# A change to a kernel

A Trainium2 kernel in Tile. Each change is traced through the code before it is run; then its result is given, and at the end why.

## The inputs

From the reference program:

~~~python
D_MODEL = 1024
BATCH = 1
SEQ = 256
DEPTH = 2
N_MIXERS = 2
N_POOL_LAYERS = (DEPTH + 1) // 2
N_DN_LAYERS = DEPTH // 2
RMS_EPS = 1e-6
POOL_WINDOWS = (2, 4, 8, 16)
POOL_GROUPS = len(POOL_WINDOWS)
POOL_GROUP_DIM = D_MODEL // POOL_GROUPS
DN_HEAD_DIM = 128
DN_HEADS = D_MODEL // DN_HEAD_DIM
DN_KEY_DIM = DN_HEADS * DN_HEAD_DIM
DN_CONV = 4
DN_CHUNK = 64
DN_IN_DIM = 4 * DN_KEY_DIM + 2 * DN_HEADS
DENSE_FF = 2816
N_EXPERTS = 8
TOP_K = 2
EXPERT_FF = 3584
DEPTH_2 = 1
MEM_LEN = 256
HD = 64
SB_HEADS = 8
FOX_HEADS = 8
MEM_HEADS = 4
MEM_HD = 128
D_SB = SB_HEADS * HD
D_FOX = FOX_HEADS * HD
D_MEM = MEM_HEADS * MEM_HD
N_BRANCH = 3
D_FF = 4 * D_MODEL
BLOCK_Q = 128
EPS = 1e-6
NEG_INF = -1e30
SPLITS = (D_SB, D_SB, D_SB, D_FOX, D_FOX, D_FOX, FOX_HEADS, D_MEM, N_BRANCH * D_MODEL)
D_IN = sum(SPLITS)
_drawn_inputs = setup_inputs
def setup_inputs(seed=0):
    out = dict(first_inputs(seed))
    for name, value in second_inputs(seed + 1).items():
        if name != "x":
            out[name + "_2"] = value
    return out
def setup_inputs(seed=0):
    import zlib
    import numpy as np
    out = dict(_drawn_inputs(seed))
    spreads = {}
    factors = {'g_mix_norm_2': 5.423,
     'g_mem_norm_2': 8.0,
     'g_fox_q_2': 8.0,
     'g_fox_k_2': 8.0,
     'g_mem_q_2': 8.0,
     'g_mem_k_2': 8.0,
     'g_mlp_norm_2': 9.36}
    for name, (base, spread) in spreads.items():
        noise = np.random.default_rng([zlib.crc32(name.encode()), seed]).standard_normal(out[name].shape)
        drawn = base * np.exp(spread * noise) if base else spread * noise
        out[name] = __import__('jax').numpy.asarray(drawn.astype(out[name].dtype))
    for name, factor in factors.items():
        out[name] = (out[name] * factor).astype(out[name].dtype)
    return out
~~~

## The kernel

This version passes the check below. Parts that the changes do not touch are left out, as marked.

~~~python
import math
from contextlib import ExitStack, contextmanager, nullcontext
import numpy as np
import concourse.bass as bass
import concourse.tile as tile
from concourse import mybir
from concourse._compat import with_exitstack
F32 = mybir.dt.float32
F32R = mybir.dt.float32r
BF16 = mybir.dt.bfloat16
I32 = mybir.dt.int32
AF = mybir.ActivationFunctionType
OP = mybir.AluOpType
AX = mybir.AxisListType
PSUM = bass.MemoryType.PSUM
D = 1024
NT = 256
KD = D // 128
FF0 = 2816
FF1 = 4096
NE = 8
FE = 3584
FFC = (1024, 1024, 1024, 512)
# ... lines 24 to 29 stand in the diff
NEG = -1.0e30
HD = 64
OFF_SBQ, OFF_SBK, OFF_SBV = 0, 512, 1024
OFF_FQ, OFF_FK, OFF_FV = 1536, 2048, 2560
OFF_FL, OFF_MQ, OFF_GT = 3072, 3080, 3592
def tblk(name, c0, k=KD, w=128):
    return (name, "t", c0, k, w)
def nrow(name, r0, c0, w, k=1):
    return (name, "n", r0, c0, w, k)
def ffn_units(pairs, up_units, down):
    out = []
    for i in range(pairs + 1):
        if i < pairs:
            out += up_units(i)
        if i:
            out += [nrow(down, 2 * (i - 1) + r, 0, D) for r in range(2)]
    return out
def plan_first():
    u = [nrow("pool_w_in", k, 0, D) for k in range(KD)]
    u += [("pool_w_group", "g", g) for g in range(4)]
# ... lines 50 to 57 stand in the diff
    for p in range(4):
        for part in range(2, 4):
            u += [tblk("dn_w_in", part * 1024 + (2 * p + r) * 128) for r in range(2)]
    u += [nrow("dn_w_out", k, 0, D) for k in range(KD)]
    return u
def plan_moe():
# ... lines 64 to 72 stand in the diff
    return u + last
def plan_second():
    w = "w_in_2"
    u = [tblk(w, OFF_FL, KD, 8)]
    def nat(c0):
        return [nrow(w, j, c0, 512, 2) for j in range(0, KD, 2)]
# ... lines 79 to 87 left out
    for c0 in (OFF_FQ, OFF_FK, OFF_FV, OFF_MQ):
        u += nat(c0)
# ... lines 90 to 92 left out
    u += [nrow("w_out_2", k, 0, D) for k in range(KD)]
# ... lines 94 to 100 left out
    if kind == "n":
        return u[4] * u[5]
    if kind == "g":
        return 512
    return u[5]
def pack_tiles(units, cap, first=()):
# ... lines 107 to 113 stand in the diff
        n += c
    tiles.append((cur, n))
    return tiles
def lay_unit(inp, u):
    w = inp[u[0]][0]
    kind = u[1]
    if kind == "t":
        _, _, c0, k, n = u
        return w[:k * 128, c0:c0 + n].reshape(k, 128, n).transpose(1, 0, 2).reshape(128, k * n)
    if kind == "n":
        _, _, r0, c0, n, k = u
        return w[r0 * 128:(r0 + k) * 128, c0:c0 + n].reshape(k, 128, n).transpose(1, 0, 2).reshape(128, k * n)
    if kind == "g":
        return w[u[2]].reshape(2, 128, 256).transpose(1, 0, 2).reshape(128, 512)
    _, _, e, r, c0, n = u
    return w[e, r * 128:(r + 1) * 128, c0:c0 + n]
def lay_stream(inp, units, cap, first=()):
    tiles = pack_tiles(units, cap, first)
    out = np.empty(128 * sum(n for _, n in tiles), np.float32)
    o = 0
    for us, n in tiles:
        blk = out[o:o + 128 * n].reshape(128, n)
        c = 0
        for u in us:
            m = unit_cols(u)
            blk[:, c:c + m] = lay_unit(inp, u)
# ... lines 140 to 142 left out
def const_cols():
    p = np.arange(128)[:, None]
    f = np.arange(128)[None, :]
    parts = {}
    parts["ident"] = (p == f)
    parts["tri"] = (p <= f)
    parts["tris"] = (p < f)
    parts["low"] = (p >= f)
    parts["ones"] = np.ones((128, 128))
    parts["ones2"] = (p // 64 == f // 64)
    parts["negi"] = np.where(p <= f, 0.0, NEG)
    parts["negs"] = np.where(p < f, 0.0, NEG)
    parts["negc"] = np.where(p >= f, 0.0, NEG)
    parts["iota"] = f + 0 * p
    for s in (1, 2, 4, 8, 16, 32, 64):
        parts["lv%d" % s] = ((p // s) == (f // s) + 1) & ((p // (2 * s)) == (f // (2 * s)))
    parts["m1t"] = ((f // 1) == (p // 1) + 1) & ((p // 2) == (f // 2))
    parts["lt8"] = np.broadcast_to((np.arange(8)[None, :] < np.arange(8)[:, None]).reshape(1, 64), (128, 64))
    icnt = np.zeros((128, 8))
    for g, w in enumerate((2, 4, 8, 16)):
        for t in range(2):
            icnt[:, t * 4 + g] = 1.0 / np.minimum(np.arange(t * 128, t * 128 + 128) + 1, w)
    parts["icnt"] = icnt
    return {k: np.ascontiguousarray(v, dtype=np.float32) for k, v in parts.items()}
def slot_const():
    f = np.broadcast_to(np.arange(128), (128, 128))
    quad = np.arange(128)[:, None] // 32 == np.arange(4)
    return np.concatenate([f % 64, 64 + f % 32, quad], axis=1).astype(np.float32)
def band_const():
    s = np.arange(128)[:, None]
    t = np.arange(256)[None, :]
    out = np.zeros((128, 4, 2, 256), np.float32)
    for g, w in enumerate((2, 4, 8, 16)):
        cnt = np.minimum(t + 1, w)
# ... lines 177 to 179 left out
    return out.reshape(128, 2048)
def small_cols(inp):
    parts = {}
    parts["conv"] = inp["dn_conv_w"][0].reshape(4, 24, 128).transpose(2, 1, 0).reshape(128, 96)
    parts["ng"] = inp["dn_norm_g"][0].reshape(128, 1)
    fq = inp["g_fox_q_2"][0]
    fk = inp["g_fox_k_2"][0]
    parts["fqg"] = np.concatenate([fq, fq]).reshape(128, 1)
# ... lines 188 to 199 stand in the diff
                     inp["final_norm_g"], inp["pool_scale"][0], inp["g_mem_norm_2"][0],
                     inp["g_mix_norm_2"][0], inp["g_mlp_norm_2"][0]])
# ... lines 202 to 208 stand in the diff
        "band": band_const(),
        "slots": slot_const(),
        "w_first": lay_stream(inp, plan_first(), RAW_D),
        "w_moe": lay_stream(inp, plan_moe(), RAW_M),
        "w_second": lay_stream(inp, plan_second(), RAW_D),
    }
CH = [(r, c) for r in range(2) for c in range(2)]
def cs(c):
    return slice(c * 128, (c + 1) * 128)
class Stream:
    def __init__(self, kb, units, src, cap, first=(), spare=()):
        self.kb, self.src, self.cap = kb, src, cap
        self.raw = None
        self.tiles = pack_tiles(units, cap, first)
        self.units = units
        self.where = []
        for i, (us, n) in enumerate(self.tiles):
            c = 0
            for u in us:
                self.where.append((i, c))
                c += unit_cols(u)
        self.offs = [0]
        for _, n in self.tiles:
            self.offs.append(self.offs[-1] + n)
        self.loaded = {}
        self.next_load = 0
        self.i = 0
        self.spare = spare
    def pool(self, i):
        return self.raw[i % len(self.raw)] if isinstance(self.raw, list) else self.raw
    def load(self, pieces=1):
        i = self.next_load
        if i >= len(self.tiles):
            return
        n = self.tiles[i][1]
        r = self.pool(i).tile([128, self.cap], F32, name="raw")
        step = n // pieces
        for c in range(0, n, step):
            ap = bass.AP(tensor=self.src.tensor, offset=self.src.offset + self.offs[i] * 128 + c,
                         ap=[[n, 128], [1, step]])
            self.kb.nc.sync.dma_start(r[:, c:c + step], ap)
        self.loaded[i] = r
        self.next_load += 1
    def plain(self, expect=None):
        u = self.units[self.i]
        assert expect is None or u[0] == expect, (u, expect)
        t, c = self.where[self.i]
        self.i += 1
        while self.next_load <= t:
            self.load()
        return self.loaded[t][:, c:c + unit_cols(u)]
    def nxt(self, expect=None):
        nc = self.kb.nc
        n = unit_cols(self.units[self.i])
        raw = self.plain(expect)
        hi = self.kb.wsp.tile([128, 1024], F32R, name="whi")
        lo = self.kb.wsp.tile([128, 1024], F32R, name="wlo")
        eng = nc.gpsimd if self.i in self.spare else nc.vector
        with self.kb.held():
            nc.scalar.copy(hi[:, :n], raw)
# ... lines 269 to 276 stand in the diff
        spots = self.tags.setdefault(tag or name, [])
        if len(spots) < bufs:
            spots.append(self.end)
            self.end += n
            assert self.end <= RAW_M
        else:
            spots.append(spots.pop(0))
        a = self.t[:, spots[-1]:spots[-1] + n]
        if dtype != F32:
            a = a.bitcast(dtype)
        if len(shape) == 3:
            a = a.rearrange("p (a b) -> p a b", a=shape[1])
        return a
class KB:
    def __init__(self, ctx, tc, I, out):
        self.ctx, self.tc, self.I, self.out = ctx, tc, I, out
# ... lines 293 to 298 stand in the diff
        nc, I = self.nc, self.I
        enter, pool = self.ctx.enter_context, self.pool
        self.cp = enter(pool("consts"))
        self.hp = enter(pool("hres"))
        self.gp = enter(pool("gp"))
        self.sp = enter(pool("small", 2))
        self.rxs = ExitStack()
        self.rx = self.rxs.enter_context(pool("rx", 4, side="right"))
        self.wsps = ExitStack()
        self.wsp = self.wsps.enter_context(pool("wsp", wsp, side="right"))
        self.h = self.hp.tile([128, 2, D], F32, name="h")
        x = I["x"].rearrange("(c p) d -> p c d", p=128)
        for c in range(2):
            nc.sync.dma_start(self.h[:, c], x[:, c])
        self.g0 = self.row(0)
# ... lines 314 to 316 left out
        nc.sync.dma_start(ct[:, :128], I["cst"][:, :128])
        self.C = {}
# ... lines 319 to 322 left out
        m = sum(w for _, w in SMALL_COLS)
        st = self.cp.tile([128, m], F32, name="smallc")
# ... lines 325 to 328 left out
        slots = self.cp.tile([128, 260], F32, name="slots")
        self.C["iotas"], self.C["quad"] = slots[:, :256], slots[:, 256:]
        self.st = Stream(self, plan_first(), I["w_first"], RAW_D)
        self.stm = Stream(self, plan_moe(), I["w_moe"], RAW_M)
        self.st2 = Stream(self, plan_second(), I["w_second"], RAW_D, spare=SPARE_2)
        def rest():
            nc.sync.dma_start(ct[:, 128:], I["cst"][:, 128:])
            nc.sync.dma_start(st, I["small"])
            nc.sync.dma_start(slots, I["slots"])
        self.rest = rest
    def start(self):
        self.st.load(self.st.tiles[0][1] // 1024)
        self.hsum(self.h, 0)
        self.hsum(self.h, 1)
    def row(self, i):
        g = self.gp.tile([128, D], F32, name="grow", bufs=2)
        r = self.I["rows"]
        self.nc.sync.dma_start(g, bass.AP(tensor=r.tensor, offset=r.offset + i * D, ap=[[0, 128], [1, D]]))
        return g
    def mm3(self, out, l, r, first, last):
        mm = self.nc.tensor.matmul
        mm(out, l[0], r[0], start=first, stop=False)
        mm(out, l[0], r[1], start=False, stop=False)
        mm(out, l[1], r[0], start=False, stop=last)
    def split_ps(self, hi, lo, ps):
        self.last_hi = self.nc.scalar.copy(hi, ps)
# ... lines 355 to 357 left out
    def first(self, ins, others):
# ... lines 359 to 363 left out
        return self.tc.high_priority(offset=n) if n else nullcontext()
# ... lines 365 to 373 left out
    def behind(self, last=None):
        hi, lo = last or (self.last_hi, self.last_lo)
        with self.tc.issue_after(hi.ins), self.tc.issue_after(lo.ins):
            yield
# ... lines 378 to 384 left out
        for _ in range(3):
# ... lines 386 to 396 left out
        for _ in range(3):
# ... lines 398 to 411 left out
        t = self.sp.tile([128, 1], F32, name="st")
        self.sts[c] = self.nc.vector.scalar_tensor_tensor(t, s[:, 0:1], EPS, s[:, 1:2], op0=OP.add, op1=OP.add)
        (self.r if r is None else r)[c] = self.rsqrt1(t, "r%d" % c)
    def norm_t(self, h, g, pool, ps, dst=None, name="xn", tname="xT", tag="pt", r=None, tpool=None, prio=1000,
               late=(), tight=False):
        nc = self.nc
        r = r or self.r
        los = []
        xn = dst or pool.tile([128, 2, D], F32, name=name)
        hi = (tpool or pool).tile([128, KD, NT], F32R, name=tname + "h")
        lo = (tpool or pool).tile([128, KD, NT], F32R, name=tname + "l")
        for c in range(2):
            with self.soon(prio):
                for q in range(2):
                    sl = slice(q * 512, (q + 1) * 512)
                    self.last_xn = nc.vector.scalar_tensor_tensor(xn[:, c, sl], h[:, c, sl], r[c], g[:, sl],
                                                                  op0=OP.mult, op1=OP.mult)
                    if late and c == 0 and q == 1:
                        self.first(self.last_xn, late)
                    p = ps.tile([128, 4, 128], F32, name=tag)
                    for j in range(4):
                        nc.tensor.transpose(p[:, j], xn[:, c, (4 * q + j) * 128:(4 * q + j + 1) * 128], self.C["ident"])
                    if tight and c == 1 and q == 1:
                        self.first(self.last_xn, los)
                    self.split_ps(hi[:, 4 * q:4 * q + 4, c * 128:(c + 1) * 128],
                                  lo[:, 4 * q:4 * q + 4, c * 128:(c + 1) * 128], p)
                    if c == 0:
                        los.append(self.last_lo)
        return xn, (hi, lo)
    def lin_t(self, st, xT, out, name, k=KD):
# ... lines 442 to 452 left out
    def small_n(self, st, xT, name, n, pool, ps, tag="pt"):
# ... lines 454 to 462 left out
        for c in range(2):
            nc.tensor.transpose(p[:, c], t[:, cs(c)], self.C["ident"][:n, :n])
        return p
    def lin_n(self, st, xT, acc, name, k=KD, group=4):
        for j in range(0, k, group):
            ws = [st.nxt(name) for _ in range(group)]
            xs = [(xT[0][:, j + i], xT[1][:, j + i]) for i in range(group)]
            self.rows_acc(ws, xs, acc, j == 0, j + group == k)
    def acc_tiles(self, ps):
        return [[ps.tile([128, 512], F32, name="acc%d%d" % (c, n)) for n in range(2)] for c in range(2)]
    def add_acc(self, acc):
        self.late = []
        for c in range(2):
            with self.soon(1000):
                for n in range(2):
                    s = self.h[:, c, n * 512:(n + 1) * 512]
                    ins = self.nc.vector.tensor_tensor(s, acc[c][n], s, op=OP.add)
# ... lines 480 to 482 left out
    def pool_layer(self, st):
        nc, tc, I = self.nc, self.tc, self.I
        with self.pool("pl", 1) as pl, self.pool("plps", 4, space=PSUM) as ps, \
                self.pool("placc", 1, space=PSUM) as pa:
            xn, xT = self.norm_t(self.h, self.g0, pl, ps)
            acc = self.acc_tiles(pa)
            self.lin_n(st, xT, acc, "pool_w_in")
            self.rest()
            band = pl.tile([128, 4, 2, NT], F32, name="band")
            nc.sync.dma_start(band, I["band"].rearrange("p (g s t) -> p g s t", g=4, s=2))
            bandr = pl.tile([128, 4, 2, NT], F32R, name="bandr")
            nc.scalar.copy(bandr, band)
            room = Slab(self.rx)
            uh = room.tile([128, 2, D], F32R, name="uh")
            ul = room.tile([128, 2, D], F32R, name="ul")
            for c in range(2):
                for n in range(2):
                    s = slice(n * 512, (n + 1) * 512)
                    self.split_ps(uh[:, c, s], ul[:, c, s], acc[c][n])
            mh = pl.tile([128, KD, NT], F32R, name="mh", tag="xTh")
            ml = pl.tile([128, KD, NT], F32R, name="ml", tag="xTl")
            for b in range(0, KD, 2):
                p = ps.tile([128, 2, NT], F32, name="pt")
                for r in range(2):
                    ch = slice((b + r) * 128, (b + r + 1) * 128)
                    gi = b // 2
                    for i, (u, s) in enumerate(((uh, 0), (ul, 0), (uh, 1), (ul, 1))):
                        nc.tensor.matmul(p[:, r], u[:, s, ch], bandr[:, gi, s], start=i == 0, stop=i == 3)
                self.split_ps(mh[:, b:b + 2], ml[:, b:b + 2], p)
            sc = self.row(5)
            icnt = self.C["icnt"]
            wg = [st.nxt("pool_w_group") for _ in range(4)]
            for c in range(2):
                for q in range(2):
                    p = ps.tile([128, 2, NT], F32, name="pt")
# ... lines 518 to 523 left out
                                     k == 0, k == 1)
                    y = pl.tile([128, 2, NT], F32, name="ysc", bufs=2)
                    for r in range(2):
                        gi = 2 * q + r
                        nc.vector.scalar_tensor_tensor(y[:, r], p[:, r], icnt[:, c * 4 + gi:c * 4 + gi + 1],
                                                       sc[:, gi * 256:(gi + 1) * 256], op0=OP.mult, op1=OP.mult)
# ... lines 530 to 536 stand in the diff
            sq = self.last_sq
            late = () if gate else self.late
            _, xT = self.norm_t(self.h, self.row(row), pl, ps, late=late, tight=not gate)
            self.hold(sq, self.last_xn, 2)
            acc = self.acc_tiles(pa)
            prev = None
            def block(name):
                p = ps.tile([128, 2, NT], F32, name="pt")
                for r in range(2):
                    self.lin_t(st, xT, p[:, r], name)
# ... lines 547 to 555 stand in the diff
                        pg = block(gate)
                        nc.scalar.activation(t, pg, AF.Silu)
                        pu = block(up)
                        nc.vector.tensor_tensor(t, pu, t, op=OP.mult)
                    else:
                        pu = block(up)
                        nc.scalar.activation(t, pu, AF.Relu)
# ... lines 563 to 566 left out
                    cur = (th, tl)
                if prev:
                    ws = [st.nxt(down) for _ in range(2)]
                    self.rows_acc(ws, [(prev[0][:, r], prev[1][:, r]) for r in range(2)], acc, i == 1, i == pairs)
                prev = cur
            if not last:
                self.add_acc(acc)
                return
            o = self.out.rearrange("(c p) d -> p c d", p=128)
            for c in range(2):
                for n in range(2):
                    sl = slice(n * 512, (n + 1) * 512)
                    nc.vector.tensor_tensor(self.h[:, c, sl], acc[c][n], self.h[:, c, sl], op=OP.add)
                    (nc.sync, nc.scalar)[n].dma_start(o[:, c, sl], self.h[:, c, sl])
    def deltanet(self, st):
        tc = self.tc
        with self.pool("dn", 1) as pl, self.pool("dnps", 2, space=PSUM) as pa, \
                self.pool("dnpm", 1, space=PSUM) as pm:
# ... lines 585 to 591 stand in the diff
        nc, C = self.nc, self.C
        mm = nc.tensor.matmul
        V = nc.vector
        p = self.small_n(st, xT, "dn_w_in", 16, pl, pm, tag="pm3")
        beta = pl.tile([128, 2, 8], F32, name="beta")
        a = pl.tile([128, 2, 8], F32, name="ain")
        V.tensor_tensor(a, p[:, :, 8:16], C["dtb"][:, None, :].to_broadcast([128, 2, 8]), op=OP.add)
# ... lines 599 to 606 left out
        nc.scalar.activation(al, C["alog"], AF.Exp)
        V.scalar_tensor_tensor(gd, gd, -1.0, al[:, None, :].to_broadcast([128, 2, 8]), op0=OP.mult, op1=OP.mult)
# ... lines 609 to 611 left out
        nc.scalar.copy(gc, p)
# ... lines 613 to 622 left out
    def dn_core(self, st, xT, dec, pl, wk, pa, pm):
        nc, C = self.nc, self.C
# ... lines 625 to 627 left out
        def proj(part, hp):
            ps = pa.tile([128, 2, NT], F32, name="pt")
# ... lines 630 to 643 left out
        def normed(part, hp, y):
            p = pm.tile([128, 4, 128], F32, name="pn", bufs=2)
            for i, (r, c) in enumerate(CH):
                nc.tensor.transpose(p[:, i], y[:, r, cs(c)], C["ident"])
# ... lines 648 to 655 left out
            V.tensor_tensor(n, p, rs[:, :, None].to_broadcast([128, 4, 128]), op=OP.mult)
            p = pm.tile([128, 2, NT], F32, name="pn", bufs=2)
            for i, (r, c) in enumerate(CH):
                nc.tensor.transpose(p[:, r, cs(c)], n[:, i], C["ident"])
# ... lines 660 to 668 left out
        for room in (qk2, kq, vs):
# ... lines 670 to 676 left out
            p = pm.tile([128, 4, 128], F32, name="pn", bufs=2)
# ... lines 678 to 700 left out
        for _ in range(3):
            self.stm.load()
        oT = (pl.tile([128, KD, NT], F32R, name="oTh", tag="xTh"), pl.tile([128, KD, NT], F32R, name="oTl", tag="xTl"))
        acc = [[pm.tile([128, 512], F32, name="pn", bufs=2) for n in range(2)],
# ... lines 705 to 707 left out
            p = pa.tile([128, 4, 128], F32, name="pt")
            for i in range(4):
                nc.tensor.transpose(p[:, i], o[:, i], C["ident"])
# ... lines 711 to 732 left out
    def dn_solve(self, hp, qT, kT, wk, pm, beta, dt):
        nc, C = self.nc, self.C
# ... lines 735 to 742 left out
        solve, _, kq, _ = self.rooms
# ... lines 744 to 752 left out
        T = solve.tile([128, 4, 64], F32, name="tinv", bufs=2)
        W = wk.tile([128, 4, 128], F32, name="winv", bufs=4)
        V.tensor_tensor(W, N, b4(C["m1t"]), op=OP.mult)
        V.tensor_tensor(W, b4(C["ident"]), W, op=OP.subtract)
# ... lines 757 to 763 left out
                nc.tensor.transpose(p[:, i], W[:, i], C["ident"])
# ... lines 765 to 779 left out
        nc, C = self.nc, self.C
# ... lines 781 to 786 left out
            nc.tensor.transpose(p[:, i], vT[:, r, cs(c)], C["ident"])
# ... lines 788 to 834 left out
    def route(self, pl, rp, ps):
        nc, tc, C, V = self.nc, self.tc, self.C, self.nc.vector
        st = self.st
# ... lines 838 to 843 left out
        hT = rp.tile([128, KD, NT], F32, name="hgT")
        hg = rp.tile([128, 2, D], F32, name="hg")
        self.hn = pl.tile([128, 2, D], F32, name="hn")
        lg = pl.tile([128, 2, NE], F32, name="lg")
        for c in range(2):
            for q in range(2):
                sl = slice(q * 512, (q + 1) * 512)
                ins = V.tensor_tensor(hg[:, c, sl], self.h[:, c, sl], g[:, sl], op=OP.mult)
                if c == 0 and q == 1:
                    self.first(ins, self.late + [self.sts[0]])
                p = ps.tile([128, 4, 128], F32, name="pt")
                for j in range(4):
                    nc.tensor.transpose(p[:, j], hg[:, c, (4 * q + j) * 128:(4 * q + j + 1) * 128], C["ident"])
                copied = nc.scalar.copy(hT[:, 4 * q:4 * q + 4, cs(c)], p)
            if c == 0:
                self.first(copied, [self.sqs[1, 0], self.sqs[1, 1]])
# ... lines 860 to 863 left out
            p = ps.tile([128, NE], F32, name="pt")
            for k in range(KD):
                mm(p, hT[:, k, cs(c)], C["rw"][:, k * NE:(k + 1) * NE], start=k == 0, stop=k == KD - 1)
            V.scalar_tensor_tensor(lg[:, c], p, self.r[c], C["rb"], op0=OP.mult, op1=OP.add)
            V.tensor_scalar(self.hn[:, c], hg[:, c], self.r[c], None, op0=OP.mult)
        self.hs = [rp.tile([128, 2, D], F32R, name=n, tag=t) for n, t in (("hnh", "hgT"), ("hnl", "hg"))]
        for c in range(2):
            nc.scalar.copy(self.hs[0][:, c], self.hn[:, c])
            V.tensor_tensor(self.hs[1][:, c], self.hn[:, c], self.hs[0][:, c].bitcast(F32), op=OP.subtract)
        rank = rp.tile([128, 2, NE], F32, name="rank")
        gt = rp.tile([128, 2, NE, NE], F32, name="gt")
        eq = rp.tile([128, 2, NE, NE], F32, name="eq")
        lb = lg[:, :, None, :].to_broadcast([128, 2, NE, NE])
        l1 = lg[:, :, :, None].to_broadcast([128, 2, NE, NE])
        V.tensor_tensor(gt, lb, l1, op=OP.is_gt)
        V.tensor_tensor(eq, lb, l1, op=OP.is_equal)
        V.tensor_tensor(eq, eq, C["lt8"].rearrange("p (a b) -> p a b", a=NE)[:, None].to_broadcast([128, 2, NE, NE]),
# ... lines 881 to 884 left out
        far = rp.tile([128, 2, NE], F32, name="far")
        selb = rp.tile([128, 2, NE], BF16, name="selb")
        V.tensor_scalar(selb, rank, 2.0, None, op0=OP.is_lt)
        V.tensor_scalar(far, rank, 2.0, 1024.0, op0=OP.is_ge, op1=OP.mult)
        p = ps.tile([128, 3, NE], F32, name="pt")
# ... lines 890 to 898 left out
        m = rp.tile([128, 2], F32, name="mx")
        V.tensor_reduce(m, lg, axis=AX.X, op=OP.max)
        V.tensor_tensor(lg, lg, m[:, :, None].to_broadcast([128, 2, NE]), op=OP.subtract)
        nc.scalar.activation(lg, lg, AF.Exp)
        self.gates = pl.tile([128, 2, NE], F32, name="gates")
        self.weigh = lg, pl.tile([128, 2], F32, name="sg")
    def gate(self):
        V = self.nc.vector
        lg, m = self.weigh
        V.tensor_tensor(lg, lg, self.sel, op=OP.mult)
# ... lines 909 to 932 stand in the diff
        self.xg = pl.tile([128, KD, NE, 96], F32, name="xg")
        for b in range(2):
            es = slice(4 * b, 4 * b + 4)
            oh = rp.tile([128, 2, 4, 96], F32R, name="oh")
            for c in range(2):
                ins = V.tensor_tensor(oh[:, c], C["iota"][:, None, :96].to_broadcast([128, 4, 96]),
                                      self.pos[:, c, es][:, :, None].to_broadcast([128, 4, 96]), op=OP.is_equal)
            if b == 0:
                with self.tc.issue_after(ins.ins):
                    self.gate()
            for k in range(KD):
                p = ps.tile([128, 4, 96], F32, name="pt")
                for c in range(2):
                    for x in self.hs:
                        mm(p, x[:, c, k * 128:(k + 1) * 128], oh[:, c],
                           start=c == 0 and x is self.hs[0], stop=c == 1 and x is self.hs[1])
                if k % 2:
                    V.tensor_copy(self.xg[:, k, es], p)
                else:
                    nc.scalar.copy(self.xg[:, k, es], p)
# ... lines 953 to 959 left out
    def spread(self, e, wk, pt):
        nc, C, V = self.nc, self.C, self.nc.vector
        og = wk.tile([128, 2, 256], F32, name="og", bufs=1)
# ... lines 963 to 965 left out
        p = pt.tile([128, 2, 2, 128], F32, name="pt")
        for r in range(2):
            for t in range(2):
                nc.tensor.transpose(p[:, r, t], og[:, t, r * 128:(r + 1) * 128], C["ident"])
        first = wk.tile([128, 2, 128], F32, name="og1")
        nc.scalar.copy(first, p[:, 0])
        more = wk.tile([128, 4, 2, 128], F32, name="og2", bufs=1)
        for n in range(4):
            nc.scalar.activation(more[:, n], p[:, 1], AF.Copy, scale=C["quad"][:, n:n + 1])
        return first, more
    def experts(self, raws):
        with self.pool("mogu", 1, space=PSUM) as pg, self.pool("most", 3, space=PSUM) as pt, \
                self.pool("mody", 1, space=PSUM) as pd:
            with self.pool("mow", 2) as wk, self.tc.manual_schedule(engines={mybir.EngineType.PE}):
                self.expert_loop(wk, pg, pt, pd)
            raws.close()
            self.rxs.close()
    def expert_loop(self, wk, pg, pt, pd):
        nc, C, V = self.nc, self.C, self.nc.vector
        mm = nc.tensor.matmul
        st = self.stm
        self.pins[2] = 0
        spreads = {}
        gx = pg.tile([128, 2, 256], F32, name="gx")
# ... lines 990 to 993 left out
        chunks = [(e, c) for e in range(NE) for c in range(len(FFC))]
        acc = {}
# ... lines 996 to 1002 left out
        def extra(r, xg, ws, w, ks=range(KD)):
            for k in ks:
                for q in range(4):
                    mm(gx[q * 32:(q + 1) * 32, r, :w], xg[:, k, 64:96], ws[k][:, q * w:(q + 1) * w],
                       start=k == 0, stop=k == KD - 1, skip_group_check=True)
        def both(r, p, xg, ws, w):
# ... lines 1009 to 1011 left out
            n = RAW_M // w
            for k in range(0, KD, n):
                ks = range(k, min(KD, k + n))
                main(p, xg, ws, w // 2, ks)
                with self.tc.If(count[e] > 64):
                    extra(r, xg, ws, w // 4, ks)
        def extra_down(hTx, ws, c):
            n = len(ws) // 4
            for f, w in enumerate(ws):
                g, j = divmod(f, n)
                for q in range(4):
                    mm(dx[q * 32:(q + 1) * 32], hTx[:, j, g * 32:(g + 1) * 32], w[:, q * 256:(q + 1) * 256],
                       start=c == 0 and f == 0, stop=c == len(FFC) - 1 and f == len(ws) - 1, skip_group_check=True)
        for e in range(NE):
            count[e] = nc.values_load(self.counts[0:1, e:e + 1], engines=(mybir.EngineType.PE,), min_val=0, max_val=NT)
        def scatter(e):
            first, more = spreads.pop(e)
            y, yx = ys.pop(e)
            for t in range(2):
                ps = [pt.tile([128, 512], F32, name="pt") for _ in range(2)]
                for n in range(2):
                    mm(ps[n], first[n * 64:(n + 1) * 64, t], y[n * 64:(n + 1) * 64], start=True, stop=True)
                with self.tc.If(count[e] > 64):
                    for n in range(4):
                        mm(ps[n // 2][:, (n % 2) * 256:(n % 2 + 1) * 256], more[:, n, t], yx,
# ... lines 1037 to 1039 left out
                    self.late = [V.tensor_tensor(hs, ps[n], hs, op=OP.add)]
        ys = {}
        for i in range(len(chunks) + 1):
            cur = None
            if i < len(chunks):
# ... lines 1045 to 1050 stand in the diff
                hid = wk.tile([128, 512], F32, name="hid")
                nc.scalar.activation(hid[:, :w // 2], p[:, :w // 2], AF.Silu)
                if ys:
                    scatter(e0)
                if c == 2:
                    spreads[e] = self.spread(e, wk, pt)
                wu = [st.plain("moe_w_up") for _ in range(KD)]
                p = pg.tile([128, 512], F32, name="pu")
                both(1, p, xg, wu, w)
                V.tensor_tensor(hid[:, :w // 2], p[:, :w // 2], hid[:, :w // 2], op=OP.mult)
                if e:
# ... lines 1062 to 1072 stand in the diff
                    acc[e0] = pd.tile([128, 512], F32, name="dacc")
                wd = [st.plain("moe_w_down") for _ in range(FFC[c0] // 128)]
                for f, wf in enumerate(wd):
                    s, j = divmod(f, len(wd) // 2)
# ... lines 1077 to 1082 stand in the diff
                    nc.tensor.transpose(p[:, j], hid[:, j * 128:(j + 1) * 128], C["ident"])
                cur_hT = wk.tile([128, 4, 128], F32, name="hT")
                nc.scalar.copy(cur_hT[:, :w // 256], p[:, :w // 256])
                with self.tc.If(count[e] > 64):
                    for j in range(w // 512):
                        nc.tensor.transpose(tx[:, j], hidx[:, j * 128:(j + 1) * 128], C["ident"])
                    if c:
                        extra_down(hTx, wd, c0)
                cur_hTx = wk.tile([128, 2, 128], F32, name="hTx")
                V.tensor_copy(cur_hTx[:, :w // 512], tx[:, :w // 512])
                cur = (e, c, cur_hT, cur_hTx)
            if prev and c0 == len(FFC) - 1:
                with self.tc.If(count[e0] > 64):
                    extra_down(hTx, wd, c0)
                y = wk.tile([128, 512], F32, name="y", bufs=1)
                nc.scalar.copy(y, acc.pop(e0))
# ... lines 1099 to 1101 left out
            prev = cur
        scatter(NE - 1)
    def block2(self, st):
        nc, V = self.nc, self.nc.vector
        with self.pool("b2", 1) as pl, ExitStack() as first:
            px = first.enter_context(self.pool("b2x", 1))
            with self.pool("b2ps", 3, space=PSUM) as pa, self.pool("b2pm", 1, space=PSUM) as pm:
                xT, finish = self.entry(px, pl, pa)
                lf, nF = self.forget(st, xT, pl, pm)
                q, k, v = self.qkv(pl)
                for b in range(4):
                    p = self.pair_t(st, xT, "w_in_2", pa)
                    nc.scalar.activation(q[:, b], p[:, 0], AF.Copy, scale=0.125)
                    nc.scalar.copy(k[:, b], p[:, 1])
                    if b == 1:
                        finish()
                self.nat(st, xT, pa, v)
                first.close()
                with self.pool("b2w", 2) as wk:
                    self.mix(st, xT, (q, k, v), lf, nF, pl, wk, pa, pm)
# ... lines 1122 to 1124 left out
    def nat(self, st, xT, pa, t):
        acc = [pa.tile([128, 512], F32, name="pt") for _ in range(2)]
        for c, p in enumerate(self.nat512(st, xT, "w_in_2", acc)):
            self.nc.scalar.copy(t[:, c], p)
        return [t[:, c] for c in range(2)]
    def entry(self, px, pl, ps):
        nc, V = self.nc, self.nc.vector
        hg = px.tile([128, 2, D], F32, name="hg")
        r2 = {}
        ss = [[self.sp.tile([128, 2], F32, name=n) for n in ("ss", "ss2")] for _ in range(2)]
# ... lines 1135 to 1143 left out
        self.first(scale(V, 0, 1), self.late)
# ... lines 1145 to 1147 left out
        t1, t2 = [[self.sp.tile([128, 1], F32, name=n) for _ in range(2)] for n in ("st", "st2")]
# ... lines 1149 to 1154 left out
        _, xT = self.norm_t(hg, self.gm, px, ps, r=r2, tpool=pl, prio=0, tight=True)
        self.hold(sq, self.last_xn, 5)
        last = self.last_hi, self.last_lo
# ... lines 1158 to 1164 left out
    def pair_t(self, st, xT, name, pa, k=KD):
        p = pa.tile([128, 2, NT], F32, name="pt")
# ... lines 1167 to 1169 left out
    def nat512(self, st, xT, name, acc):
        for k in range(0, KD, 2):
            w = st.nxt(name)
            for c in range(2):
                cs = slice(c * 128, (c + 1) * 128)
                for r in range(2):
                    self.mm3(acc[c], (xT[0][:, k + r, cs], xT[1][:, k + r, cs]),
                             (w[0][:, r * 512:(r + 1) * 512], w[1][:, r * 512:(r + 1) * 512]),
                             k + r == 0, k + r == KD - 1)
        return acc
    def heads(self, ps2, n, gain, out, wk, ps, tag="pt", bufs=None):
        nc, V = self.nc, self.nc.vector
        w = 512 // n
        for c in range(2):
            sq = wk.tile([128, 512], F32, name="hsq", tag="e2")
            nc.scalar.activation(sq, ps2[c], AF.Square)
            s = wk.tile([128, n], F32, name="hs%d" % n)
            V.tensor_reduce(s, sq.rearrange("p (h d) -> p h d", h=n), axis=AX.X, op=OP.add)
            V.tensor_scalar(s, s, 1.0 / w, EPS, op0=OP.mult, op1=OP.add)
            r = self.rsqrt(s, wk, n, "hr%d" % n)
            V.tensor_tensor(sq.rearrange("p (h d) -> p h d", h=n), ps2[c].rearrange("p (h d) -> p h d", h=n),
                            r[:, :, None].to_broadcast([128, n, w]), op=OP.mult)
            p = ps.tile([128, 4, 128], F32, name=tag, bufs=bufs)
            for j in range(4):
                nc.tensor.transpose(p[:, j], sq[:, j * 128:(j + 1) * 128], self.C["ident"])
            nc.scalar.activation(out[:, :, cs(c)], p, AF.Copy, scale=gain)
    def forget(self, st, xT, pl, pm):
        nc, C, V = self.nc, self.C, self.nc.vector
# ... lines 1198 to 1200 left out
        V.tensor_tensor(fl, p, C["bf"][:, None, :].to_broadcast([128, 2, 8]), op=OP.add)
# ... lines 1202 to 1211 left out
    def mix(self, st, xT, first, lf, nF, pl, wk, pa, pm):
        nc, C, V = self.nc, self.C, self.nc.vector
        mk, mv = self.mk, self.mv
# ... lines 1215 to 1218 left out
        raw = pl.tile([128, 2, 2, 512], F32, name="fqk", tag="merged")
# ... lines 1220 to 1222 left out
                t = wk.tile([128, 2, NT], F32, name="gate")
# ... lines 1224 to 1245 left out
        self.heads(nat(pl.tile([128, 2, 512], F32, name="mqn", tag="v2", bufs=2)), 4, C["mqg"], mq, wk, pm, tag="pr", bufs=2)
# ... lines 1247 to 1253 left out
        acc = [[pm.tile([128, 512], F32, name="pz", bufs=2) for n in range(2)],
# ... lines 1255 to 1265 left out
        nc, C, V = self.nc, self.C, self.nc.vector
# ... lines 1267 to 1295 left out
    def fox(self, hb, q, k, v, lf, nF, o, wk, pm):
        nc, C, V = self.nc, self.C, self.nc.vector
        mm = nc.tensor.matmul
        po = pm.tile([128, NT], F32, name="po")
        for r in range(2):
# ... lines 1301 to 1328 left out
                nc.tensor.transpose(pT[:, j * 128:(j + 1) * 128], z[:, j * 128:(j + 1) * 128], C["ident"])
            pt = wk.tile([128, 384], F32, name="fxp", tag="s2")
# ... lines 1331 to 1334 left out
    def mematt(self, hh, mq, mk, mv, o, wk, pm):
        nc, C, V = self.nc, self.C, self.nc.vector
# ... lines 1337 to 1354 left out
                nc.tensor.transpose(pT[:, s, c * 128:(c + 1) * 128], z[:, c, s * 128:(s + 1) * 128], C["ident"])
        pt = wk.tile([128, 2, NT], F32, name="mmp", tag="s2")
# ... lines 1357 to 1361 left out
    def rare(self, pg, pt, pd):
        st = self.stm
# ... lines 1364 to 1367 left out
        with self.tc.If(most > 96, preferred_fallthrough_block=False):
            room = [st.pool(st.next_load + i).tile([128, RAW_M], F32, name="raw") for i in range(2)]
# ... lines 1370 to 1372 left out
    def overflow(self, first, room, pg, pt, pd):
        nc, C, V = self.nc, self.C, self.nc.vector
# ... lines 1375 to 1390 left out
        V.tensor_scalar(pos, self.pos[:, 0:2], -float(first), None, op0=OP.add)
        for e in range(NE):
# ... lines 1393 to 1395 left out
            for q in range(2):
                p = pt.tile([128, 512], F32, name="pt")
# ... lines 1398 to 1401 left out
                nc.scalar.copy(xg[:, q * 512:(q + 1) * 512], p)
            p = pt.tile([128, 260], F32, name="pt")
            for c in range(2):
                nc.tensor.transpose(p[:, c * 128:(c + 1) * 128], oh[:, c], C["ident"])
            for c in range(2):
                mm(p[:, 256:257], oh[:, c], self.gates[:, c, e:e + 1], start=c == 0, stop=c == 1)
            nc.scalar.copy(oht, p[:, :257])
            acc = [pd.tile([128, 512], F32, name="dacc"), self.dx]
            f0 = 0
            for fw in FFC:
                halves = range(fw // 512)
                for part, name in enumerate(("moe_w_gate", "moe_w_up")):
                    p = [pg.tile([128, 512], F32, name=n) for n in ("pg", "pu")]
# ... lines 1415 to 1425 left out
                for s in halves:
                    p = pt.tile([128, 512], F32, name="pt")
                    for j in range(4):
                        nc.tensor.transpose(p[:, j * 128:(j + 1) * 128], hid[:, (4 * s + j) * 128:(4 * s + j + 1) * 128],
                                            C["ident"])
                    nc.scalar.copy(hT[:, s * 512:(s + 1) * 512], p)
                for k in range(fw // 128):
                    w = unit(("moe_w_down", "e", e, f0 // 128 + k, 0, D))
                    for s in range(2):
                        mm(acc[s], hT[:, k * 128:(k + 1) * 128], w[:, s * 512:(s + 1) * 512],
                           start=f0 == 0 and k == 0, stop=f0 + fw == FE and k == fw // 128 - 1)
                f0 += fw
            for s in range(2):
                ys = y[:, s * 512:(s + 1) * 512]
                nc.scalar.activation(ys, acc[s], AF.Copy, scale=oht[:, 256:257])
                for t in range(2):
                    p = pt.tile([128, 512], F32, name="pt")
# ... lines 1443 to 1446 left out
def build(ctx, tc, I, out):
    kb = KB(ctx, tc, I, out)
    kb.setup(5)
    raws = ExitStack()
    kb.st.raw = raws.enter_context(kb.pool("rawa", 3, side="right"))
# ... lines 1452 to 1469 stand in the diff
                    kb.route(pl, rp, ps)
                    kb.gf, kb.gm = kb.row(4), kb.row(7)
                    kb.gather(pl, rp, ps)
            kb.experts(raws)
        kb.wsp = kb.ctx.enter_context(kb.pool("wspb", 5, side="right"))
        kb.st2.raw = raws.enter_context(kb.pool("rawb", 3, side="right"))
        kb.block2(kb.st2)
    kb.ffn(kb.st2, 8, 16, "w_ff_up_2", "w_ff_down_2", last=True)
    raws.close()
_OUT = (1, NT, D)
def kernel(**inputs):
# ... lines 1481 to 1487 left out
    out = nc.dram_tensor("out_0_dram", (NT, D), F32, kind="ExternalOutput").ap()
# ... lines 1489 to 1491 left out
    return r.results[0]["out_0_dram"].reshape(_OUT)
~~~

## The check

Each version is built for the chip and then run in the instruction-level simulator with its race detector on. The run must end, and the outputs must be finite and agree with the reference within bounds. A version can fail by a data race, a semaphore race, a deadlock, NaN or inf, wrong values, a read of memory that it has not written, or a refusal by the build. The simulator fills memory that was never written with NaN and refuses most reads of bytes that still belong to an earlier tile. Tile gives a tile its slot at its first write; tiles of one tag take their slots in the order in which the code first writes them, while other ready work may be reordered; a deadlock over slots is found when the kernel is built. The race detector takes semaphore waits and drains, with what follows from them, as order. Queue order serves between TensorE's matmuls and transposes, except in the row-tile case below; on another engine it does not order a compute instruction's write after an earlier compute instruction's read, whatever the distance. It also counts as data races, when nothing orders them, two engines on one PSUM bank and 32-partition quadrant, reads included; two matmuls from different row tiles of one tiling mode into one bank and quadrant; and two Pool instructions in which different Q7 cores both read or both write the same 16 partitions, the cores being counted from each operand's start partition. A wait on an engine's compute instruction covers its earlier compute instructions. Most reads of SBUF or PSUM bytes last written under another tensor's name are refused, padding included.

## Change 1, to the kernel above

~~~diff
--- before.py
+++ after.py
@@ -24,6 +24,7 @@
 RAW_D = 3072
 RAW_M = 4096
 RAWS_M = 8
+MEM_AT = (1, 1)
 SPARE_2 = list(range(2, 6)) + list(range(85, 91))
 LN_EXP = "natural_log_exp_and_others"
 EPS = 1e-6
@@ -50,8 +51,6 @@
     u += ffn_units(11, lambda i: [tblk("ffn_w_gate", (2 * i + r) * 128) for r in range(2)]
                    + [tblk("ffn_w_up", (2 * i + r) * 128) for r in range(2)], "ffn_w_down")
     u += [tblk("dn_w_in", 4096, KD, 16)]
-    for c0 in (0, 512):
-        u += [nrow("w_mem_kv_2", k, c0, 512, 2) for k in range(0, KD, 2)]
     for p in range(4):
         for part in range(2):
             u += [tblk("dn_w_in", part * 1024 + (2 * p + r) * 128) for r in range(2)]
@@ -64,9 +63,13 @@
     u, last = [], []
     for e in range(NE):
         f0 = 0
-        for w in FFC:
+        for c, w in enumerate(FFC):
+            if (e, c) == MEM_AT:
+                u += [nrow("mem_2", 0, 0, D, 2)]
             for name in ("moe_w_gate", "moe_w_up"):
                 u += [(name, "e", e, k, f0, w) for k in range(KD)]
+            if (e, c) == MEM_AT:
+                u += [nrow("w_mem_kv_2", k, c0, 512, 2) for c0 in (512, 0) for k in range(0, KD, 2)]
             u += last
             last = [("moe_w_down", "e", e, (f0 + f) // 128, 0, D) for f in range(0, w, 128)]
             f0 += w
@@ -107,7 +110,7 @@
     tiles, cur, n = [], [], 0
     for u in units:
         c = unit_cols(u)
-        if n + c > (first[len(tiles)] if len(tiles) < len(first) else cap):
+        if n + c > (first[len(tiles)] if len(tiles) < len(first) else cap) or cur and cur[-1][0] == "mem_2":
             tiles.append((cur, n))
             cur, n = [], 0
         cur.append(u)
@@ -188,12 +191,13 @@
     parts["fkg"] = np.concatenate([fk, fk]).reshape(128, 1)
     parts["mqg"] = inp["g_mem_q_2"][0].reshape(128, 1)
     parts["mkg"] = inp["g_mem_k_2"][0].reshape(128, 1)
+    parts["mng"] = inp["g_mem_norm_2"][0].reshape(KD, 128).T
     parts["rw"] = inp["moe_router_w"][0].reshape(KD, 128, NE).transpose(1, 0, 2).reshape(128, KD * NE)
     for n, a in (("dtb", "dn_dt_bias"), ("alog", "dn_a_log"), ("rb", "moe_router_b"), ("bf", "b_forget_2")):
         parts[n] = np.broadcast_to(inp[a][0].reshape(1, 8), (128, 8))
     return parts
 SMALL_COLS = [("conv", 96), ("ng", 1), ("fqg", 1), ("fkg", 1), ("mqg", 1), ("mkg", 1),
-              ("dtb", 8), ("alog", 8), ("rb", 8), ("bf", 8), ("rw", 64)]
+              ("dtb", 8), ("alog", 8), ("rb", 8), ("bf", 8), ("mng", KD), ("rw", 64)]
 def lay_inputs(inputs):
     inp = {k: np.asarray(v) for k, v in inputs.items()}
     rows = np.stack([inp["norm_mix_g"][0], inp["norm_ffn_g"][0], inp["norm_mix_g"][1], inp["norm_ffn_g"][1],
@@ -202,7 +206,6 @@
     sm = small_cols(inp)
     return {
         "x": np.ascontiguousarray(inp["x"][0]),
-        "mem": np.ascontiguousarray(inp["mem_2"][0]),
         "rows": np.ascontiguousarray(rows),
         "small": np.ascontiguousarray(np.concatenate([sm[n] for n, _ in SMALL_COLS], axis=1)),
         "cst": np.concatenate([v for v in const_cols().values()], axis=1),
@@ -269,8 +272,8 @@
             eng.tensor_tensor(lo[:, :n], raw, hi[:, :n].bitcast(F32), op=OP.subtract)
         return hi, lo
 class Slab:
-    def __init__(self, pool):
-        self.t = pool.tile([128, RAW_M], F32, name="raw")
+    def __init__(self, pool=None, t=None):
+        self.t = pool.tile([128, RAW_M], F32, name="raw") if t is None else t
         self.end, self.tags = 0, {}
     def tile(self, shape, dtype, name, tag=None, bufs=1):
         n = int(np.prod(shape[1:]))
@@ -293,6 +296,7 @@
         self.nc = tc.nc
         self.r, self.sts, self.sqs = {}, {}, {}
         self.pins = [None, None, 0]
+        self.keys = None
     def pool(self, name, bufs=1, **kw):
         return self.tc.tile_pool(name=name, bufs=bufs, reuse_waits="tile", **kw)
     def setup(self, wsp):
@@ -530,7 +534,7 @@
                     hs = self.h[:, c, q * 512:(q + 1) * 512]
                     nc.vector.tensor_tensor(hs, y.rearrange("p a b -> p (a b)"), hs, op=OP.add)
                 self.hsum(self.h, c)
-    def ffn(self, st, row, pairs, up, down, gate=None, last=False, at=-1, extra=None):
+    def ffn(self, st, row, pairs, up, down, gate=None, last=False):
         nc, tc = self.nc, self.tc
         with self.pool("ff", 1) as pl, self.pool("ffps", 4, space=PSUM) as ps, \
                 self.pool("ffacc", 1, space=PSUM) as pa:
@@ -547,9 +551,6 @@
                 return p
             for i in range(pairs + 1):
                 cur = None
-                if i == at:
-                    with self.behind():
-                        extra(ps)
                 if i < pairs:
                     t = pl.tile([128, 2, NT], F32, name="hid", bufs=2)
                     if gate:
@@ -585,7 +586,6 @@
             with self.pool("dnx", 1) as px:
                 _, xT = self.norm_t(self.h, self.row(2), px, pa, tpool=pl)
                 dec = self.dn_decay(st, xT, pl, pm)
-                self.memory(st, pa, pm)
             with self.pool("dnw", 2) as wk:
                 self.dn_core(st, xT, dec, pl, wk, pa, pm)
     def dn_decay(self, st, xT, pl, pm):
@@ -909,24 +909,38 @@
         V.tensor_reduce(m, lg, axis=AX.X, op=OP.add)
         V.reciprocal(m, m)
         V.tensor_tensor(self.gates, lg, m[:, :, None].to_broadcast([128, 2, NE]), op=OP.mult)
-    def mem_norm(self, ps):
-        nc = self.nc
-        rp = Slab(self.rx)
-        mem = rp.tile([128, 2, D], F32, name="mem")
-        m = self.I["mem"].rearrange("(c p) d -> p c d", p=128)
+    def mem_norm(self, st):
+        m = st.plain("mem_2")
+        self.mem = Slab(t=st.loaded[st.where[st.i - 1][0]])
+        mem = self.mem.tile([128, 2, D], F32, name="mem")
         r = {}
         for c in range(2):
-            nc.sync.dma_start(mem[:, c], m[:, c])
             self.hsum(mem, c, r=r)
-        _, self.mT = self.norm_t(mem, self.row(6), rp, ps, dst=mem, tname="mT", r=r, tpool=Slab(self.rx))
-        self.rp = rp
-    def memory(self, st, pa, pm):
+            self.nc.vector.tensor_scalar(mem[:, c], mem[:, c], r[c], None, op0=OP.mult)
+        return mem
+    def memory(self, st, mem, pt, pg):
         nc, C = self.nc, self.C
-        acc = [pm.tile([128, 512], F32, name="pn", bufs=2) for _ in range(2)]
-        self.heads(self.nat512(st, self.mT, "w_mem_kv_2", acc), 4, C["mkg"], self.mk, self.rp, pa)
-        acc = [pm.tile([128, 512], F32, name="pm%d" % i) for i in range(2)]
-        for c, p in enumerate(self.nat512(st, self.mT, "w_mem_kv_2", acc)):
-            nc.scalar.copy(self.mv[:, c], p)
+        mT = self.mem.tile([128, KD, NT], F32, name="mT")
+        for c in range(2):
+            for q in range(2):
+                p = pt.tile([128, 4, 128], F32, name="pt")
+                for j in range(4):
+                    nc.tensor.transpose(p[:, j], mem[:, c, (4 * q + j) * 128:(4 * q + j + 1) * 128], C["ident"])
+                nc.vector.tensor_tensor(mT[:, 4 * q:4 * q + 4, cs(c)], p,
+                                        C["mng"][:, 4 * q:4 * q + 4, None].to_broadcast([128, 4, 128]), op=OP.mult)
+        for acc in ([pt.tile([128, 512], F32, name="pt") for _ in range(2)],
+                    [pg.tile([128, 512], F32, name=n) for n in ("pg", "pu")]):
+            for k in range(0, KD, 2):
+                w = st.plain("w_mem_kv_2")
+                for r in range(2):
+                    for c in range(2):
+                        nc.tensor.matmul(acc[c], mT[:, k + r, cs(c)], w[:, r * 512:(r + 1) * 512],
+                                         start=k + r == 0, stop=k + r == KD - 1)
+            if self.keys is None:
+                for c in range(2):
+                    nc.scalar.copy(self.mv[:, c], acc[c])
+            self.keys = acc
+        self.room = Slab(t=st.loaded[st.where[st.i - 1][0]])
     def gather(self, pl, rp, ps):
         nc, C, V = self.nc, self.C, self.nc.vector
         mm = nc.tensor.matmul
@@ -1045,6 +1059,8 @@
                 e, c = chunks[i]
                 w = FFC[c]
                 xg = self.xg[:, :, e]
+                if (e, c) == MEM_AT:
+                    mem = self.mem_norm(st)
                 wg = [st.plain("moe_w_gate") for _ in range(KD)]
                 p = pg.tile([128, 512], F32, name="pg")
                 both(0, p, xg, wg, w)
@@ -1062,11 +1078,13 @@
                     with self.tc.If(count[e] > 64):
                         extra(0, xg, wg, w // 4)
                         extra(1, xg, wu, w // 4)
-                if (e, c) == (1, 1):
+                if (e, c) == (1, 2):
                     self.rare(pg, pt, pd)
                 hidx = wk.tile([128, 256], F32, name="hidx")
                 nc.scalar.activation(hidx[:, :w // 4], gx[:, 0, :w // 4], AF.Silu)
                 V.tensor_tensor(hidx[:, :w // 4], gx[:, 1, :w // 4], hidx[:, :w // 4], op=OP.mult)
+                if (e, c) == MEM_AT:
+                    self.memory(st, mem, pt, pg)
             if prev:
                 e0, c0, hT, hTx = prev
                 if c0 == 0:
@@ -1077,6 +1095,8 @@
                     for n in range(2):
                         mm(acc[e0][n * 64:(n + 1) * 64], hT[:, j, s * 64:(s + 1) * 64], wf[:, n * 512:(n + 1) * 512],
                            start=c0 == 0 and f == 0, stop=c0 == len(FFC) - 1 and f == len(wd) - 1)
+            if i < len(chunks) and (e, c) == MEM_AT:
+                self.heads(self.keys, 4, C["mkg"], self.mk, self.room, pt)
             if i < len(chunks):
                 p = pt.tile([128, 4, 128], F32, name="pt")
                 for j in range(w // 256):
@@ -1452,18 +1472,17 @@
     kb.stm.raw = kb.rx
     kb.start()
     kb.pool_layer(kb.st)
+    kb.ffn(kb.st, 1, 11, "ffn_w_up", "ffn_w_down", gate="ffn_w_gate")
+    kb.deltanet(kb.st)
+    raws.close()
+    kb.wsps.close()
+    more = raws.enter_context(kb.pool("rawm", 4, side="right"))
+    kb.stm.raw = [kb.rx] * 4 + [more] * 4
+    for _ in range(4):
+        kb.stm.load()
     with kb.pool("mkv") as mkp:
         kb.mk = mkp.tile([128, 4, NT], F32, name="mk")
         kb.mv = mkp.tile([128, 2, 512], F32, name="mv")
-        kb.ffn(kb.st, 1, 11, "ffn_w_up", "ffn_w_down", gate="ffn_w_gate", at=6,
-               extra=kb.mem_norm)
-        kb.deltanet(kb.st)
-        raws.close()
-        kb.wsps.close()
-        more = raws.enter_context(kb.pool("rawm", 4, side="right"))
-        kb.stm.raw = [kb.rx] * 4 + [more] * 4
-        for _ in range(4):
-            kb.stm.load()
         with kb.pool("moe") as pl:
             with kb.pool("rt") as rp:
                 with kb.pool("rtps", 4, space=PSUM) as ps:
~~~

### Trace

1. Hunks in order.
 - Constant `MEM_AT = (1, 1)`.
 - `plan_first` loses its 8 `w_mem_kv_2` units.
 - `plan_moe` gains one `mem_2` unit before the gates of chunk (1,1), and 8 kv units after its ups.
 - `pack_tiles` closes a tile after `mem_2`.
 - `small` gains `mng` (8 columns); the `mem` DRAM input goes.
 - `Slab` may wrap an existing tile; `self.keys = None` is added.
 - `ffn` loses `at`/`extra`; `deltanet` loses `memory`.
 - `mem_norm` and `memory` are rewritten on stream tiles, with PSUM tags `pt`, `pg`, `pu`.
 - `expert_loop` calls `mem_norm`, `memory`, and `heads`; `rare` moves from (1,1) to (1,2).
 - `build` opens `mkv` after the raw pools.

2. Stream numbering. For e=0 the chunks take 4, 6, 6 and 4 tiles of 4096 columns (the fourth: 16 units of 512 plus 8 downs of 1024). Chunk (1,0) takes 16 + 4 units, 5 tiles. The total is 25, all full. `mem_2` (1024 × 2 = 2048 columns) opens tile 25, and `cur[-1][0] == "mem_2"` closes it. Gates and ups take 26 to 29, kv takes 30 and 31, and the downs of (1,0) take 32 and 33. Consumption has the same order: `mem_norm`, wg, wu, `memory`, `wd`. The expected names match at each `plain`.

3. Is anything in tile 25 read unwritten? The DMA writes columns 0:2048. `Slab(t=...)` gives `mem` columns 0:2048 and `mT` (8 × 256) columns 2048:4096, and `self.end <= RAW_M` holds at 4096. `mem[:, c]` matches the laid `(128, 2, 1024)` order. The multiplications into `mT` cover c=0,1 and q=0,1, so all 8 × 256 columns are written before the matmuls read them.

4. Values. `c0 in (512, 0)` sends the value half first. On that pass `self.keys is None` holds, so the copies go to `mv`; on the second pass `keys` is the `pg`/`pu` pair. Gain is per channel: after the transpose, channel `k*128+p` sits on partition p, and `mng` is `reshape(KD, 128).T`, so `C["mng"][:, k]` fits. A PSUM operand times an SBUF operand on VectorE is one PSUM input, which is legal. The output is SBUF. The row scale `r[c]` is applied by `tensor_scalar`. The matmuls are now plain F32 on both sides, so there is no split to keep.

5. Raw slots. `i % 8` puts 24 to 27 in `rx`, 28 to 31 in `more`, and 32 to 35 in `rx`. Tile 25 is last read by the kv matmuls, after the loads of 30 and 31, which need the slots of 22 and 23; those were consumed in (1,0). Tile 32 can take 24's slot. Tile 31 is kept by `self.room` until `heads` ends in the same iteration, and its successor 39 comes later. No cycle arises here.

6. PSUM for `memory`. Four `pt` tiles are each released by a VectorE multiply, then two `pt` accumulators by the `mv` copies. The new `pg` follows the Silu read and the new `pu` follows the `hid` multiply. `keys` holds `pg` and `pu` until `heads`, and the next `pg` comes at (1,2). The intervening down matmuls use `dacc`. `heads` then takes `pt` tiles one at a time from 3 slots. This closes provided that no hidden line holds `pt` tiles across it; the origin of `tx` is not printed.

7. Moved call `if (e, c) == (1, 2): self.rare(pg, pt, pd)`. Its raw room: tiles 34 and 35 are gates and 36 and 37 are ups, so demand loading leaves `next_load` at 38. Pools 38 % 8 = 6 and 39 % 8 = 7 are both `more`, where 36 and 37 hold two of four slots and 30 and 31 are finished. There is room.

8. PSUM of the moved call. `overflow` runs `acc = [pd.tile([128, 512], F32, name="dacc"), self.dx]`. `pd` is `self.pool("mody", 1, space=PSUM)`, so tag `dacc` has one slot. Who owns it at (1,2)? The downs lag by one chunk:
 - Iteration (1,0): prev is (0,3). Its matmuls end expert 0, then `nc.scalar.copy(y, acc.pop(e0))` reads `acc[0]`. The slot is free.
 - Iteration (1,1): the former place of `rare` was before the `if prev` block, so `dacc` was free. Later in that iteration prev is (1,0), `c0 == 0`, and `acc[e0] = pd.tile([128, 512], F32, name="dacc")` creates `acc[1]`, first written by `mm(acc[e0][...], start=c0 == 0 and f == 0, ...)`.
 - Iteration (1,2): `rare` runs before its `if prev` block. `acc[1]` holds chunk 0 of expert 1, with chunks 1, 2 and 3 still to be added in iterations (1,2), (1,3) and (2,0).
 - Iteration (2,0): `acc.pop(1)` is copied to `y`, the last access.

9. Can the overflow's `dacc` still get a slot? Its first write is a matmul inside `tc.If(most > 96)`. The branch is traced into the program whatever the runtime count. The only slot is freed by the release of `acc[1]`, which needs the `y` copy of (2,0), which needs the expert 1 matmuls of iterations (1,2) to (2,0). All those are TensorE instructions written after the If, and `self.tc.manual_schedule(engines={mybir.EngineType.PE})` names TensorE as the manually scheduled engine, so its instructions keep written order. They cannot be moved before the If block, which is itself scheduled as one unit. The block waits for the slot and the slot waits for instructions behind the block: a cycle found at build.

10. A second effect of the same move: `self.dx` at (1,2) holds expert 1's rows above 64 when `extra_down(hTx, wd, c0)` ran in (1,1) with c=1. The overflow would restart that bank with `start=f0 == 0 and k == 0`. That would damage values only when the overflow branch runs, and only if the build got that far.

11. Remaining places. `mk`/`mv` are first written in `expert_loop` inside the `mkv` scope and read in `mix`. `SMALL_COLS` and `small_cols` both gain `mng`, and `m` is a sum. Removing the old `memory` and `mem_norm` removes their `pn`, `pm0` and `pm1` uses and two rx slabs, which only eases those pools. Parts of `hsum` and `rsqrt` are left out.

12. Weighing: the stream layout, the slabs and the kv arithmetic trace clean. The single `dacc` slot, requested at (1,2) while `acc[1]` lives until (2,0), is a slot cycle certain on every schedule, and it is met at build time, before the `dx` overwrite could matter. The forecast is a deadlock.

Verdict before the run: it deadlocks (chance of passing: 6 in 100).

### Result

The version deadlocked.

~~~text
DeadlockException: Deadlock detected!
Tile grow_19913 (needed by I-19914, InstDMACopy from kernel.py::350) is waiting for a slot of tag 'grow' (without tag= or offset=, a tile's tag is its name) of pool 'gp' (bufs=2); all of that tag's slots are held by grow_4926, grow_4928.
Tile og_13783 (needed by I-13784, InstTensorScalarPtr from kernel.py::978) is waiting for a slot of tag 'og' (without tag= or offset=, a tile's tag is its name) of pool 'mow' (bufs=1); all of that tag's slots are held by og_13065.
Tile dacc_6487 (needed by I-6455, BassTileConditionalBlock from kernel.py::1388) is waiting for a slot of tag 'dacc' (without tag= or offset=, a tile's tag is its name) of pool 'mody' (bufs=1); all of that tag's slots are held by dacc_6199.
Tile raw_12799 (needed by I-12800, InstDMACopy from kernel.py::252) is waiting for a slot of tag 'raw' (without tag= or offset=, a tile's tag is its name) of pool 'rx' (bufs=4); all of that tag's slots are held by raw_6433, raw_6435, raw_6437, raw_6439.
If the tiles on a line above must be live at the same time, raise bufs= for their tag or give some of them another tag.
  line 1508, in kernel: with tile.TileContext(nc) as tc:
~~~

## Trying a fix

Steps 8 and 9 found this fault: `dacc_6487`, needed inside block `I-6455`, waits for the one slot of tag `dacc` of pool `mody`, held by `dacc_6199`, expert 1's accumulator. The moved `rare` condition set it off; restoring (1, 1) puts the overflow between experts for both `dacc` and `self.dx`.

~~~diff
--- before.py
+++ after.py
@@ -1079,5 +1079,5 @@
                         extra(0, xg, wg, w // 4)
                         extra(1, xg, wu, w // 4)
-                if (e, c) == (1, 2):
+                if (e, c) == (1, 1):
                     self.rare(pg, pt, pd)
                 hidx = wk.tile([128, 256], F32, name="hidx")
~~~

At (1,1) `acc[0]` is already copied and `acc[1]` not yet written, so `dacc` is free. The risk is the raw ring: tile 25 now stays live across `rare`. With next_load 30 the room falls in `more`, whose tiles 22, 23, 28 and 29 are finished; any likely prefetch in left-out lines blocked by tile 25 should not hold up the block. `pg` and `pu` are requested by `memory` only afterwards. A pass is likely. Chance of passing: 77 in 100.

The patched version passed the check.

The run confirms that the restored position removes the slot cycle, and that no second fault stops the check with tile 25 live across `rare`; on a chip the patched version was not run. The patch cures the fault and gives up only the later place of `rare`, while the memory work stays in the expert loop. That `self.dx` is free at (1,1), and the forecast's prefetch, rest partly on left-out lines.

## Why change 1 failed

The deciding rule is that one slot cannot serve two tiles when the later one's first write stands, in an order that is fixed, before the earlier one's last access. It comes from the printed code, `self.pool("mody", 1, space=PSUM)` with `manual_schedule` over TensorE, and from the message. Before the change the call stood in the gap between two experts: expert 0's accumulator had been copied out and expert 1's did not exist yet.

On a chip. The build stops while the instructions are being ordered, so no program exists and nothing reaches a chip.

The trace in hindsight. The forecast was right, and steps 8 and 9 decided it. The tile counts of step 2 recount correctly: 20 tiles for expert 0, and 25 before `mem_2`.

Step 7's "`next_load` at 38" rests on left-out lines of `rare`; the four `rx` tiles in the message, whose ids are only two apart, suggest loads ahead of demand. Step 6 assumes that no hidden line holds `pt` tiles.

Step 10's overwrite of `self.dx` was not run. In the patched version the call precedes expert 1's first `extra_down`, so that fault is likely absent; the lines that drain `dx` are left out.

To carry over. When a call that takes a tile from a one-slot tag is moved to another loop iteration, list which tile owns that slot there and its last access. If that access, or an instruction that it waits for, comes after the call on an engine whose order is fixed, even a conditional block that seldom runs closes a slot cycle at build.
